# A change to a kernel

A Trainium2 kernel in raw Bass. Each change is traced through the code before it is run; then its result is given, and at the end why.

## The inputs

From the reference program:

~~~python
D_MODEL = 1024
BATCH = 1
SEQ = 512
DEPTH = 1
DN_HEADS = 4
DN_HEAD_DIM = 128
DN_WIDTH = DN_HEADS * DN_HEAD_DIM
CONV_WIDTH = 4
CHUNK = 64
SWA_HEADS = 8
SWA_KV_HEADS = 2
SWA_GROUP = SWA_HEADS // SWA_KV_HEADS
SWA_HEAD_DIM = 64
SWA_WIDTH = SWA_HEADS * SWA_HEAD_DIM
SWA_KV_WIDTH = SWA_KV_HEADS * SWA_HEAD_DIM
WINDOW = 128
MIX_WIDTH = DN_WIDTH + SWA_WIDTH
IN_SIZES = (3 * DN_WIDTH, DN_WIDTH, DN_HEADS, DN_HEADS, SWA_WIDTH, SWA_KV_WIDTH, SWA_KV_WIDTH)
IN_COLS = sum(IN_SIZES)
N_EXPERTS = 32
TOP_K = 4
D_FF = D_MODEL
SWIGLU_ALPHA = 1.702
SWIGLU_LIMIT = 7.0
MOE_BLOCK = 128
EPS = 1e-6
NEG = -1e30
DEPTH_2 = 2
N_MIXERS = 2
N_Q_HEADS = 8
N_KV_HEADS = 2
HEAD_DIM = D_MODEL // N_Q_HEADS
Q_PER_KV = N_Q_HEADS // N_KV_HEADS
ROT_DIM = HEAD_DIM // 4
ROPE_THETA = 500000.0
BLOCK = 128
D_RNN = 3 * D_MODEL // 2
N_RNN_BLOCKS = 16
RNN_BLOCK_W = D_RNN // N_RNN_BLOCKS
CONV_W = 4
CONV_LEFT = 2
LRU_C = 8.0
D_FF_2 = 4 * D_MODEL
DN_ALPHA = (2.0 * DEPTH_2) ** 0.25
def setup_inputs(seed=0):
    out = dict(first_inputs(seed))
    for name, value in second_inputs(seed + 1).items():
        if name != "x":
            out[name + "_2"] = value
    return out
def setup_inputs(seed=0):
    import zlib
    import numpy as np
    out = dict(_drawn_inputs(seed))
    spreads = {}
    factors = {'norm1_w': 4.923,
     'dn_norm_w': 6.085,
     'q_norm_w': 8.0,
     'k_norm_w': 8.0,
     'sinks': 102.767,
     'norm2_w': 3.078,
     'b_router': 3.99,
     'b_up': 8.0,
     'b_down': 48.4,
     'attn_sinks_2': 64.0,
     'rnn_conv_b_2': 3.176,
     'rnn_b_a_2': 59.2,
     'rnn_b_x_2': 23.728}
    for name, (base, spread) in spreads.items():
        noise = np.random.default_rng([zlib.crc32(name.encode()), seed]).standard_normal(out[name].shape)
        drawn = base * np.exp(spread * noise) if base else spread * noise
        out[name] = jnp.asarray(drawn.astype(out[name].dtype))
    for name, factor in factors.items():
        out[name] = (out[name] * factor).astype(out[name].dtype)
    return out
~~~

## The kernel

This version passes the check below. Parts that the changes do not touch are left out, as marked.

~~~python
from contextlib import ExitStack
import numpy as np
import concourse.bass as bass
from concourse import mybir
ALU = mybir.AluOpType
ACT = mybir.ActivationFunctionType
AX_X = mybir.AxisListType.X
F32 = mybir.dt.float32
BF16 = mybir.dt.bfloat16
I32 = mybir.dt.int32
U32 = mybir.dt.uint32
P = 128
T = 512
TT = T // P
D = 1024
KT = D // P
CH = 512
# ... lines 18 to 21 left out
SH, SG, SD = 8, 2, 64
# ... lines 23 to 30 left out
QH, KH, HD = 8, 2, 128
QK = QH // KH
ROT = HD // 4
RW, RB = 96, 16
LRU_C = 8.0
# ... lines 36 to 67 left out
def build(nc, A, out, dbg=None):
    ctx = ExitStack()
    sems = {}
    def S(name):
        if name not in sems:
            sems[name] = ctx.enter_context(nc.semaphore(name))
        return sems[name]
    with ctx:
# ... lines 76 to 80 left out
        X = sb("X", [P, TT, D])
        hT = sb("hT", [P, KT, T])
        slots = sb("slots", [P, 6, KT, CH])
        work = sb("work", [P, 13312])
        stage = sb("stage", [P, D])
        tmp = sb("tmp", [P, D])
# ... lines 87 to 89 left out
        ident = sb("ident", [P, P])
# ... lines 91 to 94 left out
        small = sb("small", [P, 256])
# ... lines 96 to 98 left out
        ps = ctx.enter_context(nc.psum_tensor("ps", [P, 8, CH], F32))
# ... lines 100 to 106 left out
        def load(sp, s, src, dst=None):
            sp.wait_ge(freed[s], loads[s] + 1)
            sp.dma_start(slots[:, s] if dst is None else dst, src).then_inc(landed[s], 16)
# ... lines 110 to 146 left out
        def ada_sp(sp):
            sp.dma_start(ada_bias, A["b_ada"]).then_inc(S("ada_bias_in"), 16)
            w = A["w_ada"][0]
            with sp.Fori(0, 2) as i:
                for s in range(6):
                    sp.wait_ge(freed[s], i + 1)
                    sp.dma_start(slots[:, s], wview(w[:, bass.ds(i * 6 * CH + s * CH, CH)])).then_inc(landed[s], 16)
            with sp.Fori(0, 4) as i:
                for s in range(6):
                    sp.wait_ge(freed[s], i + 3)
                    sp.dma_start(slots[:, s], wview(w2v[i, :, s * CH:(s + 1) * CH])).then_inc(landed[s], 16)
                sp.wait_ge(S("ada_bias2_used"), i + 1)
                sp.dma_start(ada_bias2, b2v[bass.ds(i, 1), :]).then_inc(S("ada_bias_in"), 16)
# ... lines 160 to 201 left out
        def ada_act(a):
# ... lines 203 to 206 left out
            with a.Fori(0, N_ADA // 2) as i:
                for b in range(2):
                    a.wait_ge(S("ada_acc_free"), i * 2 + b + 3)
                    a.wait_ge(S("ada_out"), i * 32 + b * 16 + 16)
                    a.copy(ada_row[:, b], ps[0:1, b]).then_inc(S("ada_row_free"), 1)
                    a.drain()
                    a.dma_start(mod_dram[:, bass.ds(i * 2 * CH + b * CH, CH)], ada_row[:, b]).then_inc(S("ada_out"), 16)
# ... lines 214 to 218 left out
        def mod_load(sp, key, scale_at, shift_at, gate_at, norm=None):
            for dst, at in ((modA, scale_at), (modB, shift_at), (modG, gate_at)):
                sp.dma_start(dst[:], mod_dram[0:1, at:at + D].broadcast_to([P, D])).then_inc(S("mod_in"), 16)
            if norm is not None:
                sp.dma_start(tmp[:], norm.broadcast_to([P, D])).then_inc(S("mod_in"), 16)
        def rms_scales_dve(v, key):
# ... lines 225 to 227 left out
            v.tensor_scalar(small[:, 4:8], small[:, 0:4], 1.0 / D, EPS, ALU.mult, ALU.add).then_inc(S("var"), 1)
# ... lines 229 to 231 left out
        def rms_scales_act(a, key):
            a.wait_ge(S("var"), before("var", key) + 1)
            a.activation(small[:, 8:12], small[:, 4:8], ACT.Sqrt).then_inc(S("sd"), 1)
        def norm_dve(v, key, rms, store=None):
# ... lines 236 to 241 left out
            with v.Fori(0, TT) as t:
# ... lines 243 to 250 left out
                v.tensor_tensor(stage[:], stage[:], modB[:], ALU.add).then_inc(S("stage_ready"), 1)
# ... lines 252 to 325 left out
        def proj_act(a):
            for j in range(12):
                a.wait_ge(S("conv_ready"), j + 1)
                a.activation(qkvT[:, j], stage[:, (j % 2) * CH:(j % 2 + 1) * CH], ACT.Silu).then_inc(S("conv_silu"), 1)
# ... lines 330 to 364 left out
        def dn1_pe(pe):
            for j in range(8):
# ... lines 367 to 369 left out
                pe.matmul(ps[:, j % 2], ones[:], stage[:, (j % 2) * CH:(j % 2 + 1) * CH], start=True, stop=True).then_inc(S("sq_sum"), 1)
# ... lines 371 to 385 left out
        def dn1_act(a):
            for j in range(8):
                if j >= 2:
                    a.wait_ge(S("sq_sum"), j - 1)
                a.activation(stage[:, (j % 2) * CH:(j % 2 + 1) * CH], qkvT[:, j], ACT.Square).then_inc(S("sq_ready"), 1)
# ... lines 391 to 397 left out
            a.activation(g_s[0:C, 32:64], g_s[0:C, 32:64], ACT.Ln, bias=1.0).then_inc(S("sp_ln"), 1)
            a.activation(beta, g_s[0:C, 64:96], ACT.Sigmoid).then_inc(S("beta_ready"), 1)
            a.wait_ge(S("gcum_product"), 2)
            a.copy(grow.rearrange("p (b s) c -> p b (s c)", b=4), ps[:, 0:4]).then_inc(S("grow_out"), 1)
            a.wait_ge(S("dec_diff"), 1)
            a.activation(dec, dec, ACT.Exp).then_inc(S("dec_exp"), 1)
            a.wait_ge(S("dec_diff"), 2)
            a.activation(dec, dec, ACT.Exp).then_inc(S("dec_exp"), 1)
# ... lines 406 to 410 left out
            a.activation(grow, grow, ACT.Exp).then_inc(S("exps"), 1)
        gab_abs = g_s[0:C, 32:64]
        def dn1_act_norm(a, j):
# ... lines 414 to 417 left out
            a.activation(tmp[:, (j % 2) * CH:(j % 2 + 1) * CH], ps[:, j % 2], ACT.Sqrt, scale=f, bias=epsc[:, 0:1] if j < 4 else epsc[:, 1:2]).then_inc(S("norm_used"), 1)
        def dn1_dve(v):
# ... lines 420 to 438 left out
            v.tensor_tensor(hn(g_s[0:C, 0:32]), hn(g_s[0:C, 0:32]), consts16[0:C, 8:12].unsqueeze(1).broadcast_to([C, NC, 4]), ALU.mult).then_inc(S("g_ready"), 1)
            v.drain()
            gm = tinvT
            v.tensor_tensor(gm, g_s[0:C, 0:32].unsqueeze(2).broadcast_to([C, NS, C]),
                            upper[0:C, 0:C].unsqueeze(1).broadcast_to([C, NS, C]), ALU.mult).then_inc(S("gmask_ready"), 1)
# ... lines 444 to 461 left out
            v.tensor_tensor(dec, grow[0:C], gc, ALU.subtract).then_inc(S("grow_used"), 1)
# ... lines 463 to 468 left out
            v.wait_ge(S("exps"), 1)
# ... lines 470 to 533 left out
        def dn2_dve(v):
# ... lines 535 to 537 left out
            for n in range(NC):
# ... lines 539 to 551 left out
                v.tensor_tensor(vnew, usb, ps[0:C, 4].rearrange("p (h d) -> p h d", h=DH), ALU.subtract).then_inc(S("v_new"), 1)
# ... lines 553 to 558 left out
        def dn2_act(a):
            for n in range(NC):
                a.wait_ge(S("o_ps"), n + 1)
                a.copy(otok[(n % 2) * C:(n % 2 + 1) * C, n // 2], ps[0:C, 5]).then_inc(S("o_out"), 1)
        def mixer_loads(sp):
# ... lines 564 to 566 left out
            sp.dma_start(sinks[:, 0:SH], A["sinks"].broadcast_to([P, SH])).then_inc(S("dnw_in"), 16)
            sp.dma_start(sinks[:, SH:2 * SH], A["attn_sinks_2"].broadcast_to([P, SH])).then_inc(S("dnw_in"), 16)
        dnw = sb("dnw", [P, DD])
        qnw = sb("qnw", [P, 2 * SD])
        sinks = sb("sinks", [P, 2 * SH])
# ... lines 572 to 589 left out
        def dn3_act(a):
            a.wait_ge(S("var"), before("var", "dn") + 1)
            a.activation(o_ss, o_ss, ACT.Sqrt).then_inc(S("sd"), 1)
        swb = scratch[:, 0:2048].rearrange("p (h n) -> p h n", h=SH)
        lg = scratch[:, 2048:4096].rearrange("p (h n) -> p h n", h=SH)
# ... lines 595 to 601 left out
        def sw_load(sp):
            sp.dma_start(swb, A["k_swbias"].rearrange("p (h n) -> p h n", h=SH)).then_inc(S("swb_in"), 16)
        def sw_dve(v):
# ... lines 605 to 608 left out
            with v.Fori(0, TT) as t:
# ... lines 610 to 612 left out
                v.tensor_reduce(small[:, 0:NH], sq.rearrange("p (h d) -> p h d", d=SD), AX_X, ALU.add)
                v.drain()
                v.tensor_scalar(small[:, 0:NH], small[:, 0:NH], 1.0 / SD, EPS, ALU.mult, ALU.add).then_inc(S("sw_ms"), 1)
                v.wait_ge(S("sw_rms"), t + 1)
                v.reciprocal(small[:, 0:NH], small[:, 0:NH])
                v.drain()
                qn = sqn[:, 0:512].rearrange("p (j g d) -> p g j d", j=SQ, g=SG)
                v.tensor_tensor(qn, swtok[:, t, 0:512].rearrange("p (g j d) -> p g j d", g=SG, j=SQ),
                                small[:, 0:SH].rearrange("p (g j) -> p g j", g=SG).unsqueeze(3).broadcast_to([P, SG, SQ, SD]), ALU.mult)
                kn = sqn[:, 512:640].rearrange("p (g d) -> p g d", g=SG)
                v.tensor_tensor(kn, swtok[:, t, 512:640].rearrange("p (g d) -> p g d", g=SG),
                                small[:, SH:NH].unsqueeze(2).broadcast_to([P, SG, SD]), ALU.mult)
                v.drain()
                q8 = sqn[:, 0:512].rearrange("p (h d) -> p h d", d=SD)
                v.tensor_tensor(q8, q8, qnw[:, 0:SD].unsqueeze(1).broadcast_to([P, SH, SD]), ALU.mult)
                v.tensor_tensor(kn, kn, qnw[:, SD:2 * SD].unsqueeze(1).broadcast_to([P, SG, SD]), ALU.mult)
# ... lines 629 to 634 left out
                v.tensor_copy(kTw[:, P:2 * P], ps[:, 5, 0:P]).then_inc(S("att_qk_ready"), 1)
                v.wait_ge(S("att_scores"), t + 1)
                v.scalar_tensor_tensor(lg.rearrange("p h n -> p (h n)"), ps[:, 0:4].rearrange("p b n -> p (b n)"), SD ** -0.5, swb.rearrange("p h n -> p (h n)"), ALU.mult, ALU.add)
                v.drain()
                v.tensor_scalar(lg[:, :, 0:P], lg[:, :, 0:P], edge[:, bass.ds(t, 1)], None, ALU.add)
                v.drain()
                v.tensor_reduce(small[:, 16:24], lg, AX_X, ALU.max)
# ... lines 642 to 653 stand in the diff
                v.drain()
                v.wait_ge(S("att_pv"), t + 1)
                v.tensor_tensor(mixed[:, t, CH:2 * CH].rearrange("p (h d) -> p h d", h=SH), ps[:, 4].rearrange("p (h d) -> p h d", h=SH),
                                small[:, 32:40].unsqueeze(2).broadcast_to([P, SH, SD]), ALU.mult).then_inc(S("att_tile_done"), 1)
        edge = sb("edge", [P, TT])
        def sw_act(a):
            with a.Fori(0, TT) as t:
# ... lines 661 to 667 stand in the diff
        def sw_pe(pe):
            pe.nop().then_inc(S("att_tile_done"), 1)
            with pe.Fori(0, TT) as t:
                pe.wait_ge(S("att_normed"), t + 1)
                for j in range(4):
                    pe.transpose(ps[:, 4, j * P:(j + 1) * P], sqn[:, j * P:(j + 1) * P], ident[:])
                pe.transpose(ps[:, 5, 0:P], sqn[:, 512:640], ident[:]).then_inc(S("att_turned"), 1)
                pe.wait_ge(S("att_qk_ready"), t + 1)
                for h in range(SH):
# ... lines 677 to 679 left out
                pe.wait_ge(S("att_exp"), t + 1)
                for j in range(16):
                    h, b = j // 2, j % 2
                    ins = pe.transpose(ps[:, j // 4, (j % 4) * P:(j % 4 + 1) * P], lg[:, h, b * P:(b + 1) * P], ident[:])
                ins.then_inc(S("att_pturned"), 1)
                pe.wait_ge(S("att_pT"), t + 1)
                for h in range(SH):
# ... lines 687 to 690 left out
                pe.wait_ge(S("att_tile_done"), t + 2)
# ... lines 692 to 695 left out
        def turn_tiles_dve(v, key, src):
            with v.Fori(0, TT) as t:
                v.wait_ge(S("stage_free"), t + 1 + before("stage_free", key))
                v.tensor_copy(stage[:], src[:, t]).then_inc(S("stage_ready"), 1)
        def pair_sp(sp, w, s0):
            for h in range(2):
                load(sp, s0 + h, wview(w[:, h * CH:(h + 1) * CH]))
        def pair_pe(pe, key, s0):
            for h in range(2):
# ... lines 705 to 710 left out
                pe.drain().then_inc(freed[s0 + h], 1)
        def pair_dve_residual(v, key):
            v.nop().then_inc(S("bank_free"), TT)
            for h in range(2):
                for t in range(TT):
                    v.wait_ge(S("product"), before("product", key) + h * TT + t + 1)
                    c = slice(h * CH, (h + 1) * CH)
                    v.tensor_tensor(stage[:, 0:CH], ps[:, t], modG[:, c], ALU.mult).then_inc(S("bank_free"), 1)
# ... lines 719 to 794 left out
        def route_dve(v):
# ... lines 796 to 804 left out
            v.tensor_scalar(small[:, 0:4], top[:, :, 0], -1.0, None, ALU.mult).then_inc(S("route_step"), 1)
# ... lines 806 to 810 left out
            v.tensor_reduce(mask, oneh.rearrange("p (t j) e -> p t e j", t=TT), AX_X, ALU.add).then_inc(S("route_step"), 1)
# ... lines 812 to 827 left out
            v.tensor_reduce(ov[0:E, 1:2], ov[0:E, 2:5], AX_X, ALU.add).then_inc(S("route_step"), 1)
# ... lines 829 to 862 left out
        def h2_pool(g, key):
            g.nop().then_inc(S("h2_tile"), 1)
            with g.Fori(0, TT) as t:
                g.wait_ge(S("stage_ready"), t + 1 + before("stage_ready", key))
                g.dma_start(h2_dram[bass.ds(t * P, P), :], stage[:]).then_inc(S("h2_out"), 16)
# ... lines 868 to 889 left out
        def moe_sp_first(sp):
            for s in range(6):
                sp.wait_ge(freed[s], loads[s] + 1)
                sp.dma_start(slots[:, s], moe_w(0, s)).then_inc(landed[s], 16)
        def moe_sp(sp):
            nb = blocks(sp)
            with sp.Fori(1, nb) as b:
                e = sp.value_load(tab[0:1, bass.ds(b, 1)], min_val=0, max_val=E - 1)
                for s in range(6):
                    sp.wait_ge(freed[s], b + (loads[s] + 1))
                    sp.dma_start(slots[:, s], moe_w(e, s)).then_inc(landed[s], 16)
# ... lines 901 to 904 left out
        def moe_gather(g, b, n):
            row = g.value_load(tab[0:1, bass.ds(b, 1)] if not isinstance(b, int) else tab[0:1, b:b + 1], min_val=0, max_val=LROWS - P)
            g.dma_start(idxA[:], list_dram[bass.ds(row, P), :]).then_inc(S("idxA_in"), 16)
# ... lines 908 to 910 left out
            g.indirect_dma_start(xg, None, h2_dram, bass.IndirectOffsetOnAxis(ap=idxA[:, 0:1], axis=0)).then_inc(S("xg_in"), 16)
            return row
        def moe_pool(g):
# ... lines 914 to 917 left out
            with g.Fori(0, nb) as b:
# ... lines 919 to 922 left out
                g.dma_start(idxB[:], list_dram[bass.ds(row, P), :]).then_inc(S("idxB_in"), 16)
# ... lines 924 to 980 left out
        def moe_act(a):
            a.nop().then_inc(S("moe_turned_out"), 2)
            for j in range(2):
                a.wait_ge(S("moe_turned"), j + 1)
                a.copy(xgT[:, 4 * j:4 * j + 4].rearrange("p k n -> p (k n)"), ps[:, 6 + j]).then_inc(S("moe_turned_out"), 1)
            nb = blocks(a)
            with a.Fori(0, nb) as b:
                def out(j, dst, half):
                    a.wait_ge(S("moe_turned"), b * 4 + (j + 3))
                    a.copy(dst[:, 4 * half:4 * half + 4].rearrange("p k n -> p (k n)"), ps[:, 6 + j % 2]).then_inc(S("moe_turned_out"), 1)
                def sig(h):
                    a.wait_ge(S("g_clipped"), b * 2 + (h + 1))
                    a.activation(sbuf_, gbuf, ACT.Sigmoid, scale=ALPHA).then_inc(S("sig_ready"), 1)
# ... lines 994 to 999 left out
        def moe_dve(v):
# ... lines 1001 to 1004 left out
            with v.Fori(0, nb) as b:
                v.tensor_copy(ohb[:], ohE[:, bass.ds(b, 1)].broadcast_to([96, P])).then_inc(S("ohb_ready"), 1)
# ... lines 1007 to 1043 left out
        def ln_loads(sp, key, i, s):
            sp.dma_start(tmp[:], A["ln_g_2"][i, s:s + 1].broadcast_to([P, D])).then_inc(S("ln_in"), 16)
# ... lines 1046 to 1072 left out
        def ln_act(a, key):
            a.wait_ge(S("var"), before("var", key) + 1)
            a.activation(small[:, 8:12], small[:, 4:8], ACT.Sqrt).then_inc(S("sd"), 1)
# ... lines 1076 to 1080 left out
        qtok = work[:, 0:6144].rearrange("p (t n) -> p t n", t=TT)
        kTa = work[:, 6144:7680].rearrange("p (g n) -> p g n", g=KH)
        qTb = work[:, 7680:8704].rearrange("p (h n) -> p h n", h=QH)
        glog = work[:, 8704:10240].rearrange("p (h n) -> p h n", h=QK)
        gpT = work[:, 10240:11776].rearrange("p (j n) -> p j n", j=12)
        gqb = work[:, 11776:13312].rearrange("p (t n) -> p t n", t=TT)
        rope = modA[:, 0:TT * ROT].rearrange("p (t b n) -> p t b n", t=TT, b=2)
        rt = tmp[:, 0:640].rearrange("p (b h n) -> p b h n", b=4, h=10)
        vpad = scratch[:, 4096:5632].rearrange("p (b n) -> p b n", b=6)
        def at_loads(sp):
            sp.dma_start(rope, A["k_rope"].rearrange("p (t b n) -> p t b n", t=TT, b=2)).then_inc(S("at_in"), 16)
            sp.dma_start(gqb, A["k_gqbias"].rearrange("p (t n) -> p t n", t=TT)).then_inc(S("at_in"), 16)
        def at_pe(pe):
            for s in range(3):
                take(pe, s)
                for t in range(TT):
                    pe.wait_ge(S("bank_free"), before("bank_free", "at") + s * TT + t + 1)
                    for k in range(KT):
                        ins = pe.matmul(ps[:, t], hT[:, k, t * P:(t + 1) * P], slots[:, s, k], start=k == 0, stop=k == KT - 1)
# ... lines 1100 to 1102 left out
            for g in range(KH):
                for t in range(TT):
                    ins = pe.transpose(ps[:, 4 + g, t * P:(t + 1) * P], qtok[:, t, QH * HD + g * HD:QH * HD + (g + 1) * HD], ident[:])
            ins.then_inc(S("k_turned"), 1)
            with pe.Fori(0, TT) as t:
                pe.wait_ge(S("att_normed"), t + (TT + 1))
                for h in range(QH):
                    ins = pe.transpose(ps[:, 6 + h // 4, (h % 4) * P:(h % 4 + 1) * P], stage[:, h * HD:(h + 1) * HD], ident[:])
# ... lines 1111 to 1129 stand in the diff
                for t in range(TT):
                    v.wait_ge(S("product"), before("product", "at") + s * TT + t + 1)
                    v.tensor_copy(qtok[:, t, s * CH:(s + 1) * CH], ps[:, t]).then_inc(S("bank_free"), 1)
            v.wait_ge(S("at_in"), 32)
            v.memset(kTa, 0.0)
            v.drain()
            H = ROT // 2
            for t in range(TT):
                q = qtok[:, t, 0:1280].rearrange("p (h d) -> p h d", d=HD)
# ... lines 1139 to 1146 left out
                v.tensor_tensor(q1, rt[:, 0], rt[:, 1], ALU.subtract)
# ... lines 1148 to 1151 left out
            v.tensor_copy(kTa[:, :, P:P + T], ps[:, 4:6])
            v.memset(vpad[:, 0], 0.0)
            v.memset(vpad[:, 5], 0.0)
            v.tensor_copy(vpad[:, 1:5], qtok[:, :, 1280:1536])
            v.drain()
# ... lines 1157 to 1194 stand in the diff
                for t in range(TT):
                    v.wait_ge(S("product"), before("product", key) + h * TT + t + 1)
                    v.tensor_copy(Y[:, t, h * CH:(h + 1) * CH], ps[:, t]).then_inc(S("bank_free"), 1)
        h1T = work[:, 0:4096].rearrange("p (m n) -> p m n", m=8)
        NB = 4
        def mlp_sp(sp, i):
            w1, w2 = A["mlp_w1_2"][i], A["mlp_w2_2"][i]
            with sp.Fori(0, NB) as b:
                for s in range(2):
                    sp.wait_ge(freed[s], b + (loads[s] + 1))
                    sp.dma_start(slots[:, s], wview(w1[:, bass.ds(b * 2 * CH + s * CH, CH)])).then_inc(landed[s], 16)
                for s in range(2):
                    sp.wait_ge(freed[2 + s], b + (loads[2 + s] + 1))
                    sp.dma_start(slots[:, 2 + s], wview(w2[bass.ds(b * D, D), s * CH:(s + 1) * CH])).then_inc(landed[2 + s], 16)
            for s in range(4):
                loads[s] += NB
        def mlp_pe(pe, key):
            with pe.Fori(0, NB) as b:
                for s in range(2):
                    pe.wait_ge(landed[s], b * 16 + (16 * uses[s] + 16))
                    for m in range(4):
                        pe.wait_ge(S("hid_free"), b * 8 + (s * 4 + m + 1) + before("hid_free", key))
                        for k in range(KT):
                            ins = pe.matmul(ps[:, m], slots[:, s, k, m * P:(m + 1) * P], hT[:, k, :], start=k == 0, stop=k == KT - 1)
# ... lines 1219 to 1221 left out
                for s in range(2):
                    pe.wait_ge(landed[2 + s], b * 16 + (16 * uses[2 + s] + 16))
                    for t in range(TT):
                        pe.wait_ge(S("out_free"), b * 8 + (s * 4 + t + 1) + before("out_free", key))
                        for k in range(KT):
                            ins = pe.matmul(ps[:, 4 + t], h1T[:, k, t * P:(t + 1) * P], slots[:, 2 + s, k], start=k == 0, stop=k == KT - 1)
# ... lines 1228 to 1231 left out
        def mlp_act(a, key):
            a.nop().then_inc(S("hid_free"), 4)
            with a.Fori(0, NB) as b:
                for j in range(8):
                    a.wait_ge(S("hid"), b * 8 + (j + 1) + before("hid", key))
                    a.wait_ge(S("relu_free"), b * 8 + (j + 1) + before("relu_free", key))
                    a.activation(stage[:, (j % 2) * CH:(j % 2 + 1) * CH], ps[:, j % 4], ACT.Relu).then_inc(S("hid_free"), 1)
# ... lines 1239 to 1257 left out
        xr = work[0:RW, 0:8192].rearrange("p (n t) -> p n t", n=RB)
        uu, aa = stage[0:RW, 0:CH], stage[0:RW, CH:2 * CH]
        rr, bb = tmp[0:RW, 0:CH], tmp[0:RW, CH:2 * CH]
        hf, hb = modA[0:RW, 0:CH], modA[0:RW, CH:2 * CH]
        wg = work[0:RW, 8192:8192 + 3072].rearrange("p (j n) -> p j n", n=RW)
        rp = modB[0:RW, 0:RB * 12]
        rcw = rp[:, 0:64].rearrange("p (w n) -> p w n", w=4)
        rcb = rp[:, 64:80]
        rba = rp[:, 80:112].rearrange("p (d n) -> p d n", d=2)
        rbx = rp[:, 112:144].rearrange("p (d n) -> p d n", d=2)
        lam = rp[:, 144:176].rearrange("p (d n) -> p d n", d=2)
        def bv(a):
            return a.rearrange("a (n p) -> p (a n)", p=RW)
        def rnn_small(sp):
# ... lines 1272 to 1274 left out
            for d in range(2):
                for dst, name in ((rba, "rnn_b_a_2"), (rbx, "rnn_b_x_2"), (lam, "rnn_lam_2")):
                    sp.dma_start(dst[:, d], bv(A[name][0, d:d + 1])).then_inc(S("rnn_in"), 16)
        def rnn_w_half(sp, h):
            W = A["rnn_w_in_2"][0]
# ... lines 1280 to 1288 stand in the diff
                sp.wait_ge(S("wg_free"), 1)
            for j, name in enumerate(("rnn_w_a_2", "rnn_w_x_2")):
                sp.dma_start(wg[:, j * RB:(j + 1) * RB], A[name][0, d].rearrange("n i j -> i n j")).then_inc(S("wg_in"), 16)
        NRIN = 11 * 16
        ysA = hT[0:RW].rearrange("p k t -> p (k t)").rearrange("p (n t) -> p n t", n=8)
        ysB = scratch[0:RW, 0:4096].rearrange("p (n t) -> p n t", n=8)
        def ys(n):
            return ysA[:, n] if n < 8 else ysB[:, n - 8]
        def rnn_pe(pe):
            for h in range(2):
                for s in range(4):
                    take(pe, s)
                    for m in range(4):
                        j = h * 16 + s * 4 + m
                        if j < RB + 4:
                            pe.wait_ge(S("bank_free"), before("bank_free", "r") + j + 1)
                        else:
                            pe.wait_ge(S("z_read"), TT + j - (RB + 4) + 1)
                        for k in range(KT):
                            ins = pe.matmul(ps[0:RW, m], slots[:, s, k, m * RW:(m + 1) * RW], hT[:, k, :], start=k == 0, stop=k == KT - 1)
                        ins.then_inc(S("product"), 1)
                    pe.drain().then_inc(freed[s], 1)
        def rnn_dve(v):
            v.wait_ge(S("rnn_in"), NRIN)
            v.nop().then_inc(S("bank_free"), 4)
            for n in range(RB):
                u, y = ps[0:RW, n % 4], xr[:, n]
# ... lines 1316 to 1323 left out
        gate_dram = dram("gate_dram", (RB, RW, T))
        gst = stage[0:RW].rearrange("p (b n) -> p b n", b=2)
        def rnn_act(a):
            for n in range(RB):
                a.wait_ge(S("product"), before("product", "r") + 16 + n + 1)
                if n >= 1:
                    a.wait_ge(S("gate_out"), n * 16)
                a.activation(gst[:, n % 2], ps[0:RW, n % 4], ACT.Gelu_apprx_tanh).then_inc(S("z_read"), 1)
# ... lines 1332 to 1394 stand in the diff
                if n >= 1:
                    sp.wait_ge(S("gate_back"), n * 16)
                if n >= 2:
                    sp.wait_ge(S("gated"), n - 1)
                sp.dma_start(gin[:, n % 2], gate_dram[n]).then_inc(S("gate_back"), 16)
        def rnn3_dve(v):
            for n in range(RB):
                v.wait_ge(S("gate_back"), n * 16 + 16)
                v.tensor_tensor(xr[:, n], ys(n), gin[:, n % 2], ALU.mult).then_inc(S("gated"), 1)
# ... lines 1404 to 1408 left out
        def rnn3_pe(pe):
            pe.wait_ge(S("gated"), RB)
            for h in range(2):
                s0 = (4, 0)[h]
                take(pe, s0)
                take(pe, s0 + 1)
                for t in range(TT):
                    pe.wait_ge(S("bank_free"), before("bank_free", "_ro") + h * TT + t + 1)
                    for n in range(RB):
                        ins = pe.matmul(ps[:, t], xr[:, n, t * P:(t + 1) * P], slots[0:RW, s0 + n // 8, n % 8], start=n == 0, stop=n == RB - 1)
                    ins.then_inc(S("product"), 1)
                pe.drain().then_inc(freed[s0], 1)
                pe.drain().then_inc(freed[s0 + 1], 1)
# ... lines 1422 to 1426 left out
        def reached(sp, n):
            sp.wait_ge(S("stage_done"), 4 * n)
# ... lines 1429 to 1432 left out
        with nc.Block() as block:
            @block.sync
            def _(sp):
# ... lines 1436 to 1439 left out
                reached(sp, 7)
                moe_sp_first(sp)
                reached(sp, 10)
# ... lines 1443 to 1445 left out
                    loads[s] = 0
                for s in range(3):
                    load(sp, s, wview(A["attn_w_in_2"][0][:, s * CH:(s + 1) * CH]))
                pair_sp(sp, A["attn_w_out_2"][0], 4)
# ... lines 1450 to 1457 stand in the diff
                reached(sp, 27)
                out_sp(sp)
            def first_slots():
                landed[:] = [S(f"landed{i}") for i in range(6)]
# ... lines 1462 to 1464 left out
                def end():
                    meet(pe, "pe")
# ... lines 1467 to 1506 left out
                def end():
                    meet(v, "dve")
# ... lines 1509 to 1542 left out
                def end():
                    meet(a, "act")
# ... lines 1545 to 1575 left out
            def _(g):
                def end():
                    meet(g, "pool")
# ... lines 1579 to 1591 left out
                at_loads(g); end()
                ln_loads(g, "a", 0, 0); end()
                end()
                mod_load(g, "4", *mods(0, 1)); end()
                ln_loads(g, "b", 0, 1); end()
# ... lines 1597 to 1603 stand in the diff
                ln_loads(g, "d", 1, 1); end()
                end()
_INS = ['x', 'c', 'w_ada', 'b_ada', 'norm1_w', 'w_in', 'conv_w', 'a_log', 'dt_bias', 'dn_norm_w', 'q_norm_w', 'k_norm_w',
        'sinks', 'w_out', 'norm2_w', 'w_router', 'b_router', 'w_up', 'b_up', 'w_down', 'b_down', 'c_2', 'ada_w_2',
        'ada_b_2', 'ln_g_2', 'ln_b_2', 'attn_w_in_2', 'attn_w_out_2', 'attn_sinks_2', 'rnn_w_in_2', 'rnn_conv_w_2',
# ... lines 1609 to 1611 left out
def kernel(**inputs):
# ... lines 1613 to 1618 left out
    given = {name: inputs[name] for name in _INS}
# ... lines 1620 to 1631 left out
~~~

## The check

Each version is built for the chip and then run in the instruction-level simulator with its race detector on. The run must end, and the outputs must be finite and agree with the reference within bounds. A version can fail by a data race, a semaphore race, a deadlock, NaN or inf, wrong values, a read of memory that it has not written, or a refusal by the build. The simulator fills memory that was never written with NaN and refuses most reads of bytes that still belong to an earlier tile.

## Change 1, to the kernel above

~~~diff
--- before.py
+++ after.py
@@ -642,12 +642,10 @@
                 v.drain()
                 v.tensor_tensor(small[:, 16:24], small[:, 16:24], sinks[:, 0:SH], ALU.max)
                 v.drain()
-                v.tensor_tensor(lg, lg, small[:, 16:24].unsqueeze(2).broadcast_to([P, SH, 2 * P]), ALU.subtract)
                 v.tensor_tensor(small[:, 24:32], sinks[:, 0:SH], small[:, 16:24], ALU.subtract)
+                v.tensor_scalar(small[:, 40:48], small[:, 16:24], -1.0, None, ALU.mult)
                 v.drain().then_inc(S("att_shifted"), 1)
                 v.wait_ge(S("att_exp"), t + 1)
-                v.tensor_reduce(small[:, 32:40], lg, AX_X, ALU.add)
-                v.drain()
                 v.tensor_tensor(small[:, 32:40], small[:, 32:40], small[:, 24:32], ALU.add)
                 v.drain()
                 v.reciprocal(small[:, 32:40], small[:, 32:40])
@@ -661,7 +659,8 @@
                 a.wait_ge(S("sw_ms"), t + 1)
                 a.activation(small[:, 0:NH], small[:, 0:NH], ACT.Sqrt).then_inc(S("sw_rms"), 1)
                 a.wait_ge(S("att_shifted"), t + 1)
-                a.activation(lg, lg, ACT.Exp)
+                for h in range(SH):
+                    a.activation(lg[:, h], lg[:, h], ACT.Exp, bias=small[:, 40 + h:41 + h], accum_out=small[:, 32 + h:33 + h])
                 a.activation(small[:, 24:32], small[:, 24:32], ACT.Exp).then_inc(S("att_exp"), 1)
                 a.wait_ge(S("att_pturned"), t + 1)
                 a.copy(pT.rearrange("p (b j) n -> p b (j n)", b=4), ps[:, 0:4]).then_inc(S("att_pT"), 1)
@@ -1111,19 +1110,24 @@
                 ins.then_inc(S("att_turned"), 1)
                 pe.wait_ge(S("att_qk_ready"), t + (TT + 1))
                 for g in range(KH):
+                    if g:
+                        pe.wait_ge(S("att_shifted"), t * 2 + (g + TT))
                     for j in range(QK):
                         ins = pe.matmul(ps[:, j, 0:3 * P], qTb[:, g * QK + j], kTa[:, g, bass.ds(t * P, 3 * P)], start=True, stop=True)
                     ins.then_inc(S("att_scores"), 1)
+                for g in range(KH):
                     pe.wait_ge(S("att_exp"), t * 2 + (g + 1 + TT))
                     for j in range(12):
-                        ins = pe.transpose(ps[:, j // 4, (j % 4) * P:(j % 4 + 1) * P], glog[:, j // 3, (j % 3) * P:(j % 3 + 1) * P], ident[:])
+                        ins = pe.transpose(ps[:, 4 + j // 4, (j % 4) * P:(j % 4 + 1) * P], glogs[g][:, j // 3, (j % 3) * P:(j % 3 + 1) * P], ident[:])
                     ins.then_inc(S("att_pturned"), 1)
                     pe.wait_ge(S("att_pT"), t * 2 + (g + 1 + TT))
+                    if g:
+                        pe.wait_ge(S("att_tile_done"), t * 2 + (g + 1 + TT))
                     for j in range(QK):
                         for b in range(3):
-                            ins = pe.matmul(ps[:, 4, j * P:(j + 1) * P], gpT[:, 3 * j + b], vpad[:, bass.ds(t + b, 1), g * HD:(g + 1) * HD], start=b == 0, stop=b == 2)
+                            ins = pe.matmul(ps[:, 7, j * P:(j + 1) * P], gpT[:, 3 * j + b], vpad[:, bass.ds(t + b, 1), g * HD:(g + 1) * HD], start=b == 0, stop=b == 2)
                     ins.then_inc(S("att_pv"), 1)
-                    pe.wait_ge(S("att_tile_done"), t * 2 + (g + 2 + TT))
+                pe.wait_ge(S("att_tile_done"), t * 2 + (3 + TT))
         def at_dve(v):
             v.nop().then_inc(S("bank_free"), 4)
             for s in range(3):
@@ -1157,38 +1161,47 @@
             with v.Fori(0, TT) as t:
                 v.tensor_copy(stage[:], qtok[:, t, 0:D]).then_inc(S("att_normed"), 1)
                 v.wait_ge(S("att_turned"), t + (TT + 1))
-                v.tensor_copy(qTb.rearrange("p (b h) n -> p b (h n)", b=2), ps[:, 6:8])
-                v.drain().then_inc(S("att_qk_ready"), 1)
+                v.tensor_copy(qTb.rearrange("p (b h) n -> p b (h n)", b=2), ps[:, 6:8]).then_inc(S("att_qk_ready"), 1)
                 for g in range(KH):
+                    mx, sk, nm = (small[:, 16 * g + 4 * j:16 * g + 4 * j + 4] for j in (0, 1, 3))
+                    snk = sinks[:, SH + g * QK:SH + (g + 1) * QK]
                     v.wait_ge(S("att_scores"), t * 2 + (g + 1 + TT))
-                    v.scalar_tensor_tensor(glog, ps[:, 0:4, 0:3 * P], HD ** -0.5, gqb[:, bass.ds(t, 1)].broadcast_to([P, QK, 3 * P]), ALU.mult, ALU.add)
+                    v.scalar_tensor_tensor(glogs[g], ps[:, 0:4, 0:3 * P], HD ** -0.5, gqb[:, bass.ds(t, 1)].broadcast_to([P, QK, 3 * P]), ALU.mult, ALU.add)
                     v.drain()
-                    v.tensor_reduce(small[:, 0:4], glog, AX_X, ALU.max)
+                    v.tensor_reduce(mx, glogs[g], AX_X, ALU.max)
                     v.drain()
-                    v.tensor_tensor(small[:, 0:4], small[:, 0:4], sinks[:, SH + g * QK:SH + (g + 1) * QK], ALU.max)
+                    v.tensor_tensor(mx, mx, snk, ALU.max)
                     v.drain()
-                    v.tensor_tensor(glog, glog, small[:, 0:4].unsqueeze(2).broadcast_to([P, QK, 3 * P]), ALU.subtract)
-                    v.tensor_tensor(small[:, 4:8], sinks[:, SH + g * QK:SH + (g + 1) * QK], small[:, 0:4], ALU.subtract)
+                    v.tensor_tensor(sk, snk, mx, ALU.subtract)
+                    v.tensor_scalar(nm, mx, -1.0, None, ALU.mult)
                     v.drain().then_inc(S("att_shifted"), 1)
+                for g in range(KH):
+                    sk, sm = (small[:, 16 * g + 4 * j:16 * g + 4 * j + 4] for j in (1, 2))
                     v.wait_ge(S("att_exp"), t * 2 + (g + 1 + TT))
-                    v.tensor_reduce(small[:, 8:12], glog, AX_X, ALU.add)
+                    v.tensor_tensor(sm, sm, sk, ALU.add)
                     v.drain()
-                    v.tensor_tensor(small[:, 8:12], small[:, 8:12], small[:, 4:8], ALU.add)
-                    v.drain()
-                    v.reciprocal(small[:, 8:12], small[:, 8:12])
+                    v.reciprocal(sm, sm)
                     v.drain()
                     v.wait_ge(S("att_pv"), t * 2 + (g + 1 + TT))
-                    v.tensor_tensor(qtok[:, t, g * CH:(g + 1) * CH].rearrange("p (h d) -> p h d", h=QK), ps[:, 4].rearrange("p (h d) -> p h d", h=QK),
-                                    small[:, 8:12].unsqueeze(2).broadcast_to([P, QK, HD]), ALU.mult).then_inc(S("att_tile_done"), 1)
-                    v.drain()
+                    v.tensor_tensor(qtok[:, t, g * CH:(g + 1) * CH].rearrange("p (h d) -> p h d", h=QK), ps[:, 7].rearrange("p (h d) -> p h d", h=QK),
+                                    sm.unsqueeze(2).broadcast_to([P, QK, HD]), ALU.mult).then_inc(S("att_tile_done"), 1)
+                v.drain()
+        glogs = [glog, hT[:].rearrange("p k t -> p (k t)")[:, 0:3 * CH].rearrange("p (h n) -> p h n", h=QK)]
         def at_act(a):
             with a.Fori(0, TT) as t:
-                for g in range(KH):
+                def exps(g):
                     a.wait_ge(S("att_shifted"), t * 2 + (g + 1 + TT))
-                    a.activation(glog, glog, ACT.Exp)
-                    a.activation(small[:, 4:8], small[:, 4:8], ACT.Exp).then_inc(S("att_exp"), 1)
+                    for j in range(QK):
+                        a.activation(glogs[g][:, j], glogs[g][:, j], ACT.Exp, bias=small[:, 16 * g + 12 + j:16 * g + 13 + j],
+                                     accum_out=small[:, 16 * g + 8 + j:16 * g + 9 + j])
+                    a.activation(small[:, 16 * g + 4:16 * g + 8], small[:, 16 * g + 4:16 * g + 8], ACT.Exp).then_inc(S("att_exp"), 1)
+                def probs_out(g):
                     a.wait_ge(S("att_pturned"), t * 2 + (g + 1 + TT))
-                    a.copy(gpT.rearrange("p (b j) n -> p b (j n)", b=3), ps[:, 0:3]).then_inc(S("att_pT"), 1)
+                    a.copy(gpT.rearrange("p (b j) n -> p b (j n)", b=3), ps[:, 4:7]).then_inc(S("att_pT"), 1)
+                exps(0)
+                exps(1)
+                probs_out(0)
+                probs_out(1)
         def pair_dve_store(v, key):
             v.nop().then_inc(S("bank_free"), TT)
             for h in range(2):
@@ -1280,9 +1293,11 @@
             for s in range(4):
                 c = h * RW * RB + s * 4 * RW
                 load(sp, s, wview(W[:, c:c + 4 * RW]), slots[:, s, :, 0:4 * RW])
-        def rnn_w_out(sp, h, s0):
+        def rnn_w_out(sp, h, s0, reach=None):
             WO = A["rnn_w_out_2"][0].rearrange("(n p) c -> p n c", p=RW)
             for q in range(2):
+                if q and reach:
+                    reached(sp, reach)
                 load(sp, s0 + q, WO[:, q * 8:(q + 1) * 8, h * CH:(h + 1) * CH], slots[0:RW, s0 + q])
         def rnn_gate_loads(sp, d):
             if d:
@@ -1332,63 +1347,109 @@
                 a.drain()
                 a.dma_start(gate_dram[n], gst[:, n % 2]).then_inc(S("gate_out"), 16)
             a.wait_ge(S("gate_out"), RB * 16)
+        BB = 4
+        NBAT = 2 * RB // BB
+        def four(a):
+            return a[0:RW].rearrange("p (m t) -> p m t", m=BB)
+        flat = [slots[:, i].rearrange("p k n -> p (k n)") for i in range(6)]
+        decays = [four(flat[0][:, 0:2048]), four(flat[1][:, 0:2048]), four(flat[5][:, 0:2048])]
+        inputs = [four(flat[0][:, 2048:4096]), four(flat[1][:, 2048:4096]), four(flat[5][:, 2048:4096])]
+        mults = [four(flat[3][:, 0:2048]), four(flat[3][:, 2048:4096]), four(work[:, 11264:13312])]
+        squares = [stage[0:RW, 0:CH], stage[0:RW, CH:2 * CH], tmp[0:RW, 0:CH], tmp[0:RW, CH:2 * CH]]
         def rnn2_pe(pe):
-            for d in range(2):
-                pe.wait_ge(S("wg_in"), (d + 1) * 32)
-                for n in range(RB):
-                    j = d * RB + n
-                    if j:
-                        pe.wait_ge(S("gate_read"), j)
-                    pe.matmul(ps[0:RW, 0], wg[:, n], xr[:, n], start=True, stop=True)
-                    pe.matmul(ps[0:RW, 1], wg[:, RB + n], xr[:, n], start=True, stop=True).then_inc(S("gate_ps"), 1)
-                pe.drain().then_inc(S("wg_free"), 1)
+            for k in range(NBAT):
+                d, n0 = k * BB // RB, k * BB % RB
+                if n0 == 0:
+                    pe.wait_ge(S("wg_in"), (d + 1) * 32)
+                for m in range(BB):
+                    if k:
+                        pe.wait_ge(S("gate_read"), (k - 1) * BB + m + 1)
+                    pe.matmul(ps[0:RW, m], wg[:, n0 + m], xr[:, n0 + m], start=True, stop=True)
+                    pe.matmul(ps[0:RW, BB + m], wg[:, RB + n0 + m], xr[:, n0 + m], start=True, stop=True).then_inc(S("gate_ps"), 1)
+                if n0 == RB - BB:
+                    pe.drain().then_inc(S("wg_free"), 1)
         def rnn2_act(a):
             a.wait_ge(S("lam_abs"), 1)
             a.activation(lexp, lexp, ACT.Exp, scale=-1.0)
             a.drain()
             a.activation(lexp, lexp, ACT.Ln, bias=1.0).then_inc(S("lam_ln"), 1)
-            for j in range(2 * RB):
-                d, n = j // RB, j % RB
-                a.wait_ge(S("gate_ps"), j + 1)
-                if j:
-                    a.wait_ge(S("scan_done"), j)
-                a.activation(rr, ps[0:RW, 0], ACT.Sigmoid, bias=rba[:, d, n:n + 1])
-                a.activation(uu, ps[0:RW, 1], ACT.Sigmoid, bias=rbx[:, d, n:n + 1]).then_inc(S("gate_read"), 1)
-                a.wait_ge(S("log_a"), j + 1)
-                a.activation(aa, rr, ACT.Exp)
-                a.activation(bb, rr, ACT.Tanh, scale=-1.0).then_inc(S("exp_tanh"), 1)
-                a.wait_ge(S("one_m"), j + 1)
-                a.activation(bb, bb, ACT.Sqrt).then_inc(S("mult_ready"), 1)
+            a.wait_ge(S("lam_abs"), 2)
+            def front(k):
+                d, n0 = k * BB // RB, k * BB % RB
+                A_, U_, M_ = decays[k % 3], inputs[k % 3], mults[k % 3]
+                if k >= 3:
+                    a.wait_ge(S("scan_done"), k - 2)
+                for m in range(BB):
+                    n = n0 + m
+                    a.wait_ge(S("gate_ps"), k * BB + m + 1)
+                    a.activation(A_[:, m], ps[0:RW, m], ACT.Sigmoid, bias=rba[:, d, n:n + 1])
+                    a.activation(U_[:, m], ps[0:RW, BB + m], ACT.Sigmoid, bias=rbx[:, d, n:n + 1]).then_inc(S("gate_read"), 1)
+                a.drain()
+                for m in range(BB):
+                    n = n0 + m
+                    a.activation(M_[:, m], A_[:, m], ACT.Tanh, scale=lamn[:, d, n:n + 1])
+                a.drain()
+                for m in range(BB):
+                    n = n0 + m
+                    a.activation(A_[:, m], A_[:, m], ACT.Exp, scale=lam[:, d, n:n + 1]).then_inc(S("exp_tanh"), 1)
+            for k in range(NBAT + 1):
+                if k < NBAT:
+                    front(k)
+                if k:
+                    a.wait_ge(S("one_m"), k)
+                    a.activation(mults[(k - 1) % 3], mults[(k - 1) % 3], ACT.Sqrt).then_inc(S("mult_ready"), 1)
         lexp = hf[:, 0:32].rearrange("p (d n) -> p d n", d=2)
+        lneg = hb[:, 0:32].rearrange("p (d n) -> p d n", d=2)
+        lamn = rp[:, 0:32].rearrange("p (d n) -> p d n", d=2)
+        def rnn2_pool(g):
+            for k in range(NBAT):
+                if k * BB == RB - BB:
+                    rnn_gate_loads(g, 1)
+                for m in range(BB):
+                    g.wait_ge(S("exp_tanh"), k * BB + m + 1)
+                    if k:
+                        g.wait_ge(S("one_m"), k)
+                    a_ = decays[k % 3][:, m]
+                    g.tensor_tensor(squares[m], a_, a_, ALU.mult).then_inc(S("log_a"), 1)
         def rnn2_dve(v):
-            v.tensor_scalar(hb[:, 0:32].rearrange("p (d n) -> p d n", d=2), lam, -1.0, None, ALU.mult)
-            v.drain()
-            v.tensor_tensor(lexp, hb[:, 0:32].rearrange("p (d n) -> p d n", d=2), lam, ALU.max).then_inc(S("lam_abs"), 1)
+            v.tensor_scalar(lneg, lam, -1.0, None, ALU.mult)
+            v.drain()
+            v.tensor_tensor(lexp, lneg, lam, ALU.max).then_inc(S("lam_abs"), 1)
             v.wait_ge(S("lam_ln"), 1)
-            v.scalar_tensor_tensor(lam, hb[:, 0:32].rearrange("p (d n) -> p d n", d=2), 0.0, lexp, ALU.max, ALU.add)
-            v.drain()
-            v.tensor_scalar(lam, lam, -LRU_C, None, ALU.mult)
-            v.drain()
-            for j in range(2 * RB):
-                d, n = j // RB, j % RB
-                v.wait_ge(S("gate_read"), j + 1)
-                v.tensor_scalar(rr, rr, lam[:, d, n:n + 1], None, ALU.mult).then_inc(S("log_a"), 1)
-                v.tensor_tensor(uu, uu, xr[:, n], ALU.mult)
-                v.wait_ge(S("exp_tanh"), j + 1)
-                v.tensor_tensor(hb, aa, aa, ALU.mult)
-                v.drain()
-                v.scalar_tensor_tensor(bb, hb, 1.0, bb, ALU.add, ALU.mult).then_inc(S("one_m"), 1)
-                v.wait_ge(S("mult_ready"), j + 1)
-                v.tensor_tensor(uu, uu, bb, ALU.mult)
-                v.drain()
-                if d == 0:
-                    v.tensor_tensor_scan(ys(n), aa, uu, 0.0, ALU.mult, ALU.add).then_inc(S("scan_done"), 1)
+            v.scalar_tensor_tensor(lam, lneg, 0.0, lexp, ALU.max, ALU.add)
+            v.drain()
+            v.tensor_scalar(lamn, lam, LRU_C, None, ALU.mult)
+            v.drain()
+            v.tensor_scalar(lam, lamn, -1.0, None, ALU.mult).then_inc(S("lam_abs"), 1)
+            def ends(k):
+                d, n0 = k * BB // RB, k * BB % RB
+                A_, U_, M_ = decays[k % 3], inputs[k % 3], mults[k % 3]
+                v.wait_ge(S("mult_ready"), k + 1)
+                v.tensor_tensor(U_, U_, M_, ALU.mult)
+                v.drain()
+                for m in range(BB):
+                    if d == 0:
+                        ins = v.tensor_tensor_scan(ys(n0 + m), A_[:, m], U_[:, m], 0.0, ALU.mult, ALU.add)
+                    else:
+                        ins = v.tensor_tensor_scan(M_[:, m, ::-1], A_[:, m, ::-1], U_[:, m, ::-1], 0.0, ALU.mult, ALU.add)
+                v.drain()
+                if d:
+                    y4 = (ysA if n0 < 8 else ysB)[:, n0 % 8:n0 % 8 + BB]
+                    v.tensor_tensor(y4, y4, M_, ALU.add)
                     v.drain()
-                else:
-                    v.tensor_tensor_scan(hf[:, ::-1], aa[:, ::-1], uu[:, ::-1], 0.0, ALU.mult, ALU.add).then_inc(S("scan_done"), 1)
-                    v.drain()
-                    v.tensor_tensor(ys(n), ys(n), hf, ALU.add)
-                    v.drain()
+                v.drain().then_inc(S("scan_done"), 1)
+            for k in range(NBAT + 1):
+                if k < NBAT:
+                    n0 = k * BB % RB
+                    A_, U_, M_ = decays[k % 3], inputs[k % 3], mults[k % 3]
+                    v.wait_ge(S("gate_read"), (k + 1) * BB)
+                    v.tensor_tensor(U_, U_, xr[:, n0:n0 + BB], ALU.mult)
+                    for m in range(BB):
+                        v.wait_ge(S("log_a"), k * BB + m + 1)
+                        v.scalar_tensor_tensor(M_[:, m], squares[m], 1.0, M_[:, m], ALU.add, ALU.mult)
+                    v.drain().then_inc(S("one_m"), 1)
+                if k:
+                    ends(k - 1)
         gin = stage[0:RW].rearrange("p (b n) -> p b n", b=2)
         def rnn3_loads(sp):
             for n in range(RB):
@@ -1450,8 +1511,8 @@
                 reached(sp, 14)
                 mlp_sp(sp, 0)
                 rnn_w_half(sp, 0)
-                rnn_w_out(sp, 0, 4)
                 rnn_w_half(sp, 1)
+                rnn_w_out(sp, 0, 4, reach=22)
                 rnn_w_out(sp, 1, 0)
                 reached(sp, 23)
                 mlp_sp(sp, 1)
@@ -1597,7 +1658,7 @@
                 end()
                 mod_load(g, "5", *mods(1, 0)); end()
                 rnn_small(g); rnn_gate_loads(g, 0); end()
-                rnn_gate_loads(g, 1); end()
+                rnn2_pool(g); end()
                 rnn3_loads(g); ln_loads(g, "c", 1, 0); end()
                 end()
                 mod_load(g, "6", *mods(1, 1)); end()
~~~

### Trace

1. The diff, in order.
 - `sw_dve`/`sw_act`: the row subtract and row sum go. ACT does one Exp per head with `bias=small[:,40+h]`, `accum_out=small[:,32+h]`.
 - `at_pe`: scores in banks 0-3, probability transposes in banks 4-6, PV in bank 7, split into two g loops with new waits.
 - `at_dve`/`at_act`: `glogs[0]`=glog, `glogs[1]` in hT columns 0:1536; `small` columns 16g..16g+15.
 - `rnn_w_out(reach=)`: slot 5 is loaded after `reached(22)`.
 - rnn2: batches of four, buffers in slots 0, 1, 3, 5 and `work[11264:13312]`; Pool squares; new `lamn`.
 - Queue order of `sp`; Pool runs `rnn2_pool`.

2. sw softmax. DVE writes 16:24 (max), drains, writes 24:32 and 40:48, then `v.drain().then_inc(S("att_shifted"), 1)`. ACT waits t+1 before reading the biases. Eight Exps write `lg[:, h]` and 32..39; the ninth increments `att_exp`. DVE reads 32:40 after `att_exp`. Could the eight be unfinished? The Trainium skill calls the ScalarE queue strict FIFO, and the old code likewise signalled its unsignalled `lg` Exp through the second Exp. Next trip, ACT rewrites 32:40 only after DVE's later drains and `att_shifted`. exp(l-max) and its sum are unchanged in value.

3. Attention counts, TT=4. After sw: `att_shifted`, `att_exp`, `att_pturned`, `att_pT`, `att_pv` are 4 and `att_tile_done` is 5 (a nop plus four).
 - t=0, g=1 scores wait `att_shifted` >= 0+1+4 = 5, DVE's first group, after its read of banks 0-3.
 - Transposes wait `att_exp` 5, then 6.
 - g=1 PV waits `att_tile_done` >= 6, the first tile: bank 7 has been read.
 - Trip end waits 7, both tiles.
 - t=2: 9, `att_exp` 9 and 10, tile 10, end 11. t=3: 11, tile 12, end 13; DVE supplies 5+8=13.

4. Does any cycle form? PE: scores 0, shifted 0, scores 1, exp 0, turn 0, pT 0, PV 0, exp 1, turn 1. DVE does both shifts before waiting on `att_exp`. ACT does exps(0), exps(1), probs_out(0), probs_out(1). exps(1) needs only scores 1, which need only shift 0. No cycle.

5. Banks. Bank 6 and bank 7 hold q transposes; DVE copies `ps[:, 6:8]` and increments `att_qk_ready` on that copy, which PE awaits before scores. K transposes in banks 4 and 5 are copied by `kTa[:, :, P:P + T], ps[:, 4:6]` before the loop. ACT reads 4:7 between `att_pturned` and `att_pT`, and PE refills only after `att_pT`. gpT: ACT's second copy overwrites PV 0's operand, but its `att_pturned` comes from a transpose after PV 0, and the Trainium skill states matmuls complete in program order. Next trip's q transposes follow tile count 2t+7.

6. `glogs[1]`. 4 x 384 = 1536 fp32 of hT's 4096. hT's readers here are the qkv matmuls, earlier on PE than the scores that DVE awaits. DVE writes the whole view before the max, Exp and transposes read it. `small`: g=0 uses 0..15, g=1 16..31, so ACT's g=0 sums do not meet DVE's g=1 work. The final drain is once per t, enough because the next trip's reuse follows more semaphores. Both Python names exist before the Block traces them.

7. Slots. rnn1 uses slots 0-3; `sp` now loads half 0, half 1, slot 4, waits `reached(22)`, then slots 5, 0, 1. Is 22 the end of rnn2? Counting back from Pool's last `end()` as 27 (`reached(sp, 27)` precedes output): ln d 26, mod 6 25, `end()` 24, rnn3 23, rnn2_pool 22. The anchors agree: `reached(sp, 23)` before mlp 1 is the end of rnn3, and at_loads lands on 14, where mlp 0 begins. The forward list is partly left out. Slot 4 is not scratch; slot 3 is reloaded only after 23. Load counts per slot keep their order. rnn3's wait for slot 5 needs no earlier `sp` work beyond 22, so no hang.

8. Other rnn2 bytes. xr ends at 8192 and wg at 11264; the third mults block is 11264:13312, the end of work. Squares use stage and tmp, which rnn2 used before; the gate stores from stage are awaited by `gate_out`. `lamn` covers rcw's first 32 columns, whose conv use was the preceding stage. ysA/ysB are untouched.

9. rnn2 handshakes, BB=4, eight batches. PE batch k, lane m waits `gate_read` (k-1)*4+m+1, then rewrites banks m and 4+m, both read by then. ACT front(k>=3) waits `scan_done` k-2, the release of batch k-3, which used the same buffers. k=3 waits 1; k=7 waits 5. Tanh and Exp are separated by drains. Pool waits `exp_tanh` and `one_m` k before overwriting squares; DVE waits `log_a` k*4+m+1. `one_m` k+1 follows a drain, and ACT takes Sqrt after it. `ends(k-1)` waits `mult_ready` k.

10. Cycle test. ACT: front0, front1, sqrt0, front2, sqrt1, front3. DVE: body0, body1, ends0, body2, ends1. front3 needs ends0, which needs sqrt0, already issued after body0. At the close k=8 is sqrt7 and ends7. Pool at k=3 waits `wg_free` 1 before batch 3; PE's batch 3 needs `gate_read` 12 from front2 only. Then `wg_in` 64 frees PE's batch 4. No cycle.

11. Values. `lamn`=8*softplus, `lam`=-`lamn`; Tanh(lamn*r) equals the former tanh of -rr, and (a²+1)*tanh = 1-a². Backward scans land in M_ and are added to the matching ysA or ysB four. A per-partition scale or bias is legal on ScalarE; Pool touches only SBUF. `lam_abs` 2 follows the last write of `lam`; `lamn` was drained before.

12. Forecast: no fault follows from the printed lines. The riskiest new access is the slot 5 load against the rnn2 scratch there, closed by `reached(sp, reach)` with 22, whose stage number rests on a backward count. The check should pass.

Verdict before the run: it passes the check (chance of passing: 86 in 100).

### Result

The version passed the check.

## Why change 1 passed

A near version deadlocked:

~~~text
DeadlockException: Deadlock detected!
simulate(): machine quiescent with 51 timeline(s) still parked — deadlock:
  core 0 I-2530: parked on SemWait { wait: SyncWait { sync_type: semaphore, id: 195, ant_name: Some("gate_read"), wait_mode: sem_ge_imm, wait_value: Some(9), wait_reg: None }, receive_overhead_ns: 29 }
  core 0 I-333: parked on SemWait { wait: SyncWait { sync_type: semaphore, id: 129, ant_name: Some("stage_done"), wait_mode: sem_ge_imm, wait_value: Some(88), wait_reg: None }, receive_overhead_ns: 0 }
[cut]
~~~

From that version to this one:

~~~diff
--- before.py
+++ after.py
@@ -1403,6 +1403,7 @@
         lamn = rp[:, 0:32].rearrange("p (d n) -> p d n", d=2)
         def rnn2_pool(g):
-            rnn_gate_loads(g, 1)
             for k in range(NBAT):
+                if k * BB == RB - BB:
+                    rnn_gate_loads(g, 1)
                 for m in range(BB):
                     g.wait_ge(S("exp_tanh"), k * BB + m + 1)
~~~

The easiest place to break was Pool's load of the second direction's gate weights. `rnn_gate_loads(g, 1)` waits `wg_free` 1, which PE raises only after batch 3. For that batch PE waits `gate_read` (k-1)*4+m+1, that is 9 to 12, all from ACT's `front(2)`.

ACT issues `front(2)` only after front 0, front 1 and a wait for `one_m` 1. DVE gives `one_m` 1 after `log_a` 1 to 4, which are Pool's own squares of batch 0. In the near version Pool stood at the load before any square, so the circle closed: `gate_read` stopped at 8. The message agrees, with `gate_read` parked at 9 and `stage_done` at 88 = 4*22, the `reached` wait for slot 5. The message names no engine; PE and the sync queue are read from the code. The rest of the circle is derived, since the list is cut.

`if k * BB == RB - BB:` puts the load at k = 3. By then Pool has issued the squares of batches 0 to 2, the last of which wait for the `exp_tanh` of `front(2)`, so `front(2)` has run, PE can finish batch 3 and `wg_free` comes. The squares of batch 3 are not needed for that. The deciding rule comes from the code and the message: an in-order queue must not wait for work that needs its own later instructions.

The trace in hindsight. The forecast was right. Step 10 decided it: Pool waits `wg_free` 1 at k = 3, and PE's batch 3 needs `gate_read` up to 12, supplied by front2. Step 12 nevertheless named the slot 5 load as the riskiest access, while the near version shows that the placement of Pool's load was the tighter point.

Step 7 rested on a backward count because the forward stage list is left out. The printed 88 confirms the wait on stage 22, and the pass shows no race on slot 5 in the simulator. Step 8's remark on the conv use of `rcw` rested on left-out lines of `rnn_dve`. No run on a chip is shown.

To carry over. When work moves to a queue that also issues a waiting load, follow that load's semaphore back through every engine and check that none of its producers needs an instruction placed later on the same queue.
